# A change to a kernel

A Trainium2 kernel in raw Bass for eight cores. Each change is traced through the code before it is run; then its result is given, and at the end why.

## The inputs

From the reference program:

~~~python
D_MODEL = 1024
BATCH = 4
SEQ = 8192
DEPTH = 2
DEC_BATCH = 8
DEC_SEQ = 32
PAST_LEN = 1024
CHUNK = 64
EPS = 1e-6
N_HEADS = 16
N_KV_HEADS = 2
GROUP = N_HEADS // N_KV_HEADS
HEAD_DIM = 64
WINDOW = 128
WINDOW_CHUNKS = WINDOW // CHUNK
ATTN_WIDTH = N_HEADS * HEAD_DIM
KV_WIDTH = N_KV_HEADS * HEAD_DIM
POOL_WINDOWS = (2, 4, 8, 16)
POOL_GROUPS = 4
POOL_GROUP_WIDTH = D_MODEL // 8
POOL_WIDTH = POOL_GROUPS * POOL_GROUP_WIDTH
POOL_STATE = 16 - 1
SGU_LEN = 128
SGU_GROUPS = 4
SGU_GROUP_WIDTH = D_MODEL // 8
SGU_WIDTH = SGU_GROUPS * SGU_GROUP_WIDTH
N_BRANCH = 3
Q_END = ATTN_WIDTH
K_END = Q_END + KV_WIDTH
V_END = K_END + KV_WIDTH
POOL_END = V_END + POOL_WIDTH
SU_END = POOL_END + SGU_WIDTH
SV_END = SU_END + SGU_WIDTH
N_IN = SV_END + N_BRANCH * D_MODEL
IN_SPLITS = (Q_END, K_END, V_END, POOL_END, SU_END, SV_END)
D_FF = 2816
CONV_W = 3
kernel_name = "chunk_causal_hybrid_gated_encoder_step"
def setup_inputs(seed: int = 0) -> dict:
    key = jax.random.key(seed)
    ks = jax.random.split(key, 28)
    def nrm(k, shape, scale):
        return jax.random.normal(k, shape, jnp.float32) * scale
    win_cache = min(WINDOW, PAST_LEN)
    return {
        "x_prompt": nrm(ks[0], (BATCH, SEQ, D_MODEL), 1.0),
        "x_sample": nrm(ks[1], (DEC_BATCH, DEC_SEQ, D_MODEL), 1.0),
        "c_prompt": nrm(ks[2], (BATCH, D_MODEL), 1.0),
        "c_sample": nrm(ks[3], (DEC_BATCH, D_MODEL), 1.0),
        "cache_k_win": nrm(ks[4], (DEPTH, DEC_BATCH, win_cache, N_KV_HEADS, HEAD_DIM), 1.0),
        "cache_v_win": nrm(ks[5], (DEPTH, DEC_BATCH, win_cache, N_KV_HEADS, HEAD_DIM), 1.0),
        "state_pool": nrm(ks[6], (DEPTH, DEC_BATCH, POOL_STATE, POOL_WIDTH), 1.0),
        "state_ffn_conv": nrm(ks[7], (DEPTH, DEC_BATCH, CONV_W - 1, D_FF), 1.0),
        "norm1_g": 1.0 + nrm(ks[8], (DEPTH, D_MODEL), 0.05),
        "norm2_g": 1.0 + nrm(ks[9], (DEPTH, D_MODEL), 0.05),
        "w_ada": nrm(ks[10], (DEPTH, D_MODEL, 6 * D_MODEL), 0.5 * D_MODEL ** -0.5),
        "b_ada": nrm(ks[11], (DEPTH, 6 * D_MODEL), 0.02),
        "w_in": nrm(ks[12], (DEPTH, D_MODEL, N_IN), D_MODEL ** -0.5),
        "attn_sink": nrm(ks[13], (DEPTH, N_HEADS), 0.5),
        "w_o_attn": nrm(ks[14], (DEPTH, ATTN_WIDTH, D_MODEL), ATTN_WIDTH ** -0.5),
        "pool_w": nrm(ks[15], (DEPTH, POOL_GROUPS, POOL_GROUP_WIDTH, POOL_GROUP_WIDTH), POOL_GROUP_WIDTH ** -0.5),
        "pool_scale": 1.0 + nrm(ks[16], (DEPTH, POOL_WIDTH), 0.1),
        "w_o_pool": nrm(ks[17], (DEPTH, POOL_WIDTH, D_MODEL), POOL_WIDTH ** -0.5),
        "sgu_norm_g": 1.0 + nrm(ks[18], (DEPTH, SGU_WIDTH), 0.05),
        "sgu_w": nrm(ks[19], (DEPTH, SGU_GROUPS, SGU_LEN, SGU_LEN), SGU_LEN ** -0.5),
        "sgu_b": 1.0 + nrm(ks[20], (DEPTH, SGU_GROUPS, SGU_LEN), 0.1),
        "w_o_sgu": nrm(ks[21], (DEPTH, SGU_WIDTH, D_MODEL), SGU_WIDTH ** -0.5),
        "w_out": nrm(ks[22], (DEPTH, D_MODEL, D_MODEL), D_MODEL ** -0.5),
        "ffn_w_up": nrm(ks[23], (DEPTH, D_MODEL, 2 * D_FF), D_MODEL ** -0.5),
        "ffn_conv_w": nrm(ks[24], (DEPTH, CONV_W, D_FF), CONV_W ** -0.5),
        "ffn_conv_b": nrm(ks[25], (DEPTH, D_FF), 0.02),
        "ffn_w_down": nrm(ks[26], (DEPTH, D_FF, D_MODEL), D_FF ** -0.5),
        "final_norm_g": 1.0 + nrm(ks[27], (D_MODEL,), 0.05),
    }
~~~

## The kernel

This version passes the check below. Parts that the changes do not touch are left out, as marked.

~~~python
import numpy as np
from contextlib import ExitStack
import concourse.bass as bass
import concourse.mybir as mybir
from concourse.bass_utils import run_bass_kernel_spmd
F32 = mybir.dt.float32
BF16 = mybir.dt.bfloat16
AF = mybir.ActivationFunctionType
ALU = mybir.AluOpType
D = 1024
KT = 8
DFF = 2816
FT = 22
EPS = 1e-6
HALO = 384
HALF = 4096
NTOK = HALO + HALF
NTILES = 9
NBUF = 4
S_N1G, S_N2G, S_PSC, S_CW, S_CB, S_BADA, S_SINK, S_SNG, S_SGB = 0, 8, 16, 20, 86, 108, 156, 172, 176
NS = 688
KINDS = ([("sv", 0, 4096), ("q", 0, 4096), ("q", 1, 4096), ("kv", 0, 2048), ("pu", 0, 4096), ("su", 0, 4096)]
         + [("gate", i, 3072) for i in range(8)] + [("wo", i, 4096) for i in range(4)] + [("wout", i, 4096) for i in range(2)]
         + [("up", i, 4096) for i in range(11)] + [("down", i, 2816) for i in range(8)])
ROW = {k[:2]: n for n, k in enumerate(KINDS)}
WIDTH = {k[:2]: k[2] for k in KINDS}
ITEMS = [(0, 0)]
for _t in range(1, NTILES):
    ITEMS += [(_t, 0), (_t - 1, 1)]
ITEMS.append((NTILES - 1, 1))
NI = len(ITEMS)
# ... lines 32 to 39 left out
class Banks:
    def __init__(self):
        self.full = [Sig("full%d" % b) for b in range(8)]
        self.free = [Sig("free%d" % b) for b in range(8)]
        self.again()
    def again(self):
        self.turn, self.bank, self.before, self.tenants, self.now = 0, {}, {}, [[] for _ in range(8)], [None] * 8
    def take(self, key, b=None, wide=1):
        if b is None:
            b = self.turn % 8
            self.turn += 1
        self.bank[key] = b
        self.before[key] = [k for k in self.now[b:b + wide] if k is not None]
# ... lines 53 to 64 left out
    def then_inc(self, sig, key, by=1):
        if sig.name[:4] == "free":
            self.lets[key] = self.lets.get(key, 0) + 1
        else:
            sig.up(key, by)
        if self.raw is not None:
            self.raw.then_inc(sig.h, by)
# ... lines 72 to 74 left out
    def wait_ge(self, sig, key):
        if self.raw is None:
            return
        v = sig.at[key]
        if self.met.get(sig.name, 0) < v:
            self.met[sig.name] = v
            self.raw.wait_ge(sig.h, v)
    def matmul(self, out, l, r, start, stop):
        return Ins(self.raw and self.raw.matmul(out, lhsT=l, rhs=r, start=start, stop=stop), self.lets)
    def activation(self, **kw):
        return Ins(self.raw and self.raw.activation(**kw), self.lets)
# ... lines 86 to 99 left out
class Seg:
    def __init__(self, kind, c0, n, r):
        self.kind, self.c0, self.n, self.r = kind, c0, n, r
        self.cs = slice(c0, c0 + n)
def prompt_cols(t):
    return HALO if t == 0 else 512
# ... lines 106 to 112 stand in the diff
    return out + ([Seg("S", HALO, 32, 1)] if t == 0 else [])
def span(i, what):
    return slice(first(i, what), cols(ITEMS[i][0]))
def blocks(i):
    t = ITEMS[i][0]
    out = [(c // 128, c, 128) for c in range(first(i, "mix"), prompt_cols(t), 128)]
    return out + ([(HALO // 128, HALO, 32)] if t == 0 else [])
def key_blocks(i):
    t = ITEMS[i][0]
# ... lines 122 to 127 stand in the diff
    if i == 0 and kind == "up":
        return 1, g
    if i == 1 and (kind, g) == ("gate", 0):
        return 1, 11
    return None
def build_program():
    nc = bass.Bass("TRN2", target_bir_lowering=False)
    st = ExitStack()
    def din(name, shape):
        return nc.dram_tensor(name, list(shape), F32, kind="ExternalInput").ap()
    def dout(name, shape):
        return nc.dram_tensor(name, list(shape), F32, kind="ExternalOutput").ap()
    xTp = din("xTp", [D, NTOK])
    xTs = din("xTs", [D, 32])
    cT_d = din("cT", [128, KT, 2])
# ... lines 143 to 146 left out
    fng_d = din("fng", [128, KT])
# ... lines 148 to 173 left out
    XT = [sb("xT%d" % i, [128, KT, 512], F32) for i in range(3)]
    HT = [sb("hT%d" % i, [128, KT, 512], BF16) for i in range(2)]
    qT = sb("qT", [128, KT, 512], BF16)
    yaT = sb("yaT", [128, KT, 512], BF16)
# ... lines 178 to 191 left out
    vn = sb("vn", [128, 4, 512], BF16)
# ... lines 193 to 195 left out
    acc = [sb("acc%d" % i, [128, 512], F32) for i in range(4)]
# ... lines 197 to 200 left out
    fng = sb("fng", [128, KT], F32)
# ... lines 202 to 208 left out
    cT = sb("cT", [128, KT, 2], F32)
    scT = sb("scT", [128, KT, 2], BF16)
    modT = [sb("modT%d" % l, [128, 48, 2], F32) for l in range(2)]
    s1 = [sb("s1_%d" % l, [128, KT, 2], F32) for l in range(2)]
    s2 = [sb("s2_%d" % l, [128, KT, 2], F32) for l in range(2)]
    g1h = [sb("g1h_%d" % l, [128, KT, 2], F32) for l in range(2)]
    es = [sb("es%d" % l, [128, 16], F32) for l in range(2)]
    ss4 = sb("ss4", [128, 8], F32)
# ... lines 217 to 223 left out
    psum = st.enter_context(nc.psum_tensor("ps", [128, 8, 512], F32))
    sguw_f = acc[0][:, :].rearrange("p (g i) -> p g i", g=4)
    sgumask = acc[1][:, 0:128]
    ps = Banks()
# ... lines 228 to 233 left out
    SC, SQ, RSTD, H, RS, SSQ, LN, AB, ACC0, GELU, PUIN, ES = [Sig(n) for n in (
        "silu_c", "squares", "rstd", "h", "rs4", "ss4", "act_step", "ab", "acc0", "gelu_a", "pool_state_in", "exp_sink")]
    INIT, MOD, NT, FIN, SQF, DT, VN, SS0, PU, SGU, PM, M, APV, ACC, ROWS, STEP = [Sig(n) for n in (
        "constants", "mod", "norm_tmp", "y_rows", "squares_f", "d", "vn", "ss4_zero", "pool_kept", "sgu", "p_masked",
        "merged", "a_kept", "acc", "rows", "dve_step")]
    signals = (W + XIN + OUT + ps.full + ps.free + [LD, LDS, LDG, LDC, SGW, SNGR, YOUT, SC, SQ, RSTD, H, RS, SSQ, LN, AB, ACC0, GELU, PUIN,
# ... lines 240 to 242 left out
    def evicted(key):
        return ps.free[ps.bank[key]], key
    groups = [("ada", 0, g) for g in range(4)]
    def queue(i, kind, n):
        for g in range(n):
            groups.append((i, kind, g))
# ... lines 249 to 256 stand in the diff
            for d2 in range(2):
                groups.append((i, "gate", 2 * m + d2))
# ... lines 259 to 264 stand in the diff
        queue(i, "up", 11)
        queue(i, "down", 8)
    place = {key: n for n, key in enumerate(groups)}
    used = {}
    def pe_program(e):
        def bank(key, b=None, wide=1):
            b = ps.take(key, b, wide)
            for k in ps.before[key]:
                e.wait_ge(*evicted(k))
            return psum[:, b, :], ps.full[b]
        def group(key, k):
            n = place[key]
            e.wait_ge(W[n % NBUF], n)
            return wbuf[n % NBUF][:, 0:WIDTH[key[1:]]].rearrange("p (k c) -> p k c", k=k)
        def done(gkey, said):
            used[place[gkey]] = said
            after = ada_after(*gkey)
            if after:
                mod_group(*after)
        def mod_group(l, g):
# ... lines 285 to 287 left out
            wv = wbuf[n % NBUF][:].rearrange("p (k c) -> p k c", k=8)
            pb, full = bank(key)
            e.wait_ge(SC, 0)
            for f4 in range(4):
                for k in range(KT):
# ... lines 293 to 302 stand in the diff
                    e.wait_ge(SQF, (i, k))
                    src = G if i < NI - 1 else HT[0]
                else:
                    e.wait_ge(SQ, (i, w, k))
                    src = HT[i % 2]
                ins = e.matmul(pb[:, cs], ones_bf[:], src[:, k, cs], k == 0, k == KT - 1)
            ins.then_inc(full, key)
        def proj(i, key, wv, col0, what, w):
            pb, full = bank(key)
            cs = span(i, what)
            for k in range(KT):
                e.wait_ge(H, (i, w, k))
                ins = e.matmul(pb[:, cs], wv[:, k, col0:col0 + 128], HT[i % 2][:, k, cs], k == 0, k == KT - 1)
            ins.then_inc(full, key)
            return full, key
        def rows(i, key, c0, n, wv, cs):
            pb, full = bank(key)
            for k in range(KT):
# ... lines 321 to 337 stand in the diff
                        said = proj(j, (j, "q", gq * 4 + f4), wv, f4 * 128, "mix", 1)
                    done((j, "q", gq), said)
            if j >= 1:
                norm(j - 1, 2)
            if j >= 2 and ITEMS[j - 2][1] == 1:
                norm(j - 2, "f")
            if j < NI:
                wv = group((j, "kv", 0), 8)
                said = proj(j, (j, "k"), wv, 0, "in", 1)
                pb, full = bank((j, "v"))
                for b in key_blocks(j):
                    for k in range(KT):
                        ins = e.matmul(pb[:, b * 128:(b + 1) * 128], HT[j % 2][:, k, b * 128:(b + 1) * 128], wv[:, k, 128:256],
                                       k == 0, k == KT - 1)
                ins.then_inc(full, (j, "v"))
                said = full, (j, "v")
                if sample or last:
                    said = rows(j, (j, "kvrows"), HALO if sample else nP - 128, 32 if sample else 128, wv, slice(0, 256))
                done((j, "kv", 0), said)
                wv = group((j, "pu", 0), 8)
                for g4 in range(4):
                    said = proj(j, (j, "pu", g4), wv, g4 * 128, "in", 1)
                if sample or last:
                    said = rows(j, (j, "purows"), HALO if sample else nP - 32, 32, wv, slice(0, 512))
                done((j, "pu", 0), said)
                wv = group((j, "su", 0), 8)
                for g4 in range(4):
                    said = proj(j, (j, "su", g4), wv, g4 * 128, "mix", 1)
                done((j, "su", 0), said)
        def pool_map(j, gi, b=None):
            t, l = ITEMS[j]
            cs = span(j, "mix")
            e.wait_ge(LDG, "all")
            pb, full = bank((j, "pool", gi), b)
            e.wait_ge(DT, (j, gi))
            if t == 0:
                e.wait_ge(DT, (j, "s", gi))
            e.matmul(pb[:, cs], poolw[l][:, gi, :], dT[:, gi, cs], True, True).then_inc(full, (j, "pool", gi))
        def gate_sum(j, g4, b=None):
            l = ITEMS[j][1]
            e.wait_ge(INIT, ("sguw", 1))
            e.wait_ge(VN, (j, blocks(j)[-1][0]))
            pb, full = bank((j, "sgu", g4), b)
            for b, c0, n in blocks(j):
                ins = e.matmul(pb[:, c0:c0 + n], vn[0:n, b, g4 * 128:(g4 + 1) * 128], sguw[l][0:n, g4, 0:n], True, True)
            ins.then_inc(full, (j, "sgu", g4))
# ... lines 384 to 389 stand in the diff
                    for br in range(3):
                        said = proj(i, (i, "gate", br, dt_), wv, br * 128, "mix", 1)
                    done((i, "gate", dt_), said)
                if m == 0:
                    e.wait_ge(*evicted((i, "pool", 3)))
                    e.wait_ge(SGU, (i, 3))
                    e.wait_ge(*evicted((i, "t", len(steps(i)) - 1)))
                wb = group((i, "wo", m), 1)[:, 0, :]
# ... lines 398 to 400 left out
                for d2 in range(2):
                    dt_ = 2 * m + d2
                    for what, wk, src, nk in (("oa", wa, yaT, 8), ("op", wp, dT, 4), ("og", wg, uuT, 4)):
                        pb, full = bank((i, what, dt_))
                        for k in range(nk):
                            ins = e.matmul(pb[:, cs], wk[:, k, d2 * 128:(d2 + 1) * 128], src[:, k, cs], k == 0, k == nk - 1)
                        ins.then_inc(full, (i, what, dt_))
# ... lines 408 to 413 stand in the diff
                    dt_ = gq * 4 + f4
                    pb, full = bank((i, "out", dt_))
                    for k in range(KT):
                        e.wait_ge(M, (i, k))
                        ins = e.matmul(pb[:, cs], wv[:, k, f4 * 128:(f4 + 1) * 128], qT[:, k, cs], k == 0, k == KT - 1)
                    ins.then_inc(full, (i, "out", dt_))
# ... lines 420 to 425 stand in the diff
                    proj(i, (i, "a", 2 * j + fi), wv, fi * 128, "ff", 2)
                    said = proj(i, (i, "b", 2 * j + fi), wv, 256 + fi * 128, "ff", 2)
# ... lines 428 to 438 stand in the diff
            done((i, "down", dt_), (full, (i, "down", dt_)))
        def scores(j, r):
            t, l = ITEMS[j]
            c0, nq, hh = steps(j)[r]
            sb_ = [bank((j, "s", r, g), 2 * g, 2) for g in range(2)]
            for kb in range(2):
                for g in range(2):
                    rows_ = slice(64 * g, 64 * g + 64)
                    if nq == 128:
                        kk, nk = KK[l][rows_, c0 + 128 * kb:c0 + 128 * kb + 128], 128
                    elif kb == 0:
# ... lines 450 to 452 left out
                    ins = e.matmul(psum[0:nk, 2 * g + kb, 0:4 * nq], kk, qT[rows_, 4 * hh:4 * hh + 4, c0:c0 + nq], True, True)
                    if kb == 1:
                        ins.then_inc(sb_[g][1], (j, "s", r, g))
        def values(j, r):
            t, l = ITEMS[j]
            c0, nq, hh = steps(j)[r]
            _, full = bank((j, "o", r), 4, 2)
            for g in range(2):
                e.wait_ge(PM, (j, r, g))
                for x in range(4):
                    for kb in range(2):
                        if nq == 128:
                            vv, nk = VV[l][:, c0 // 128 + kb, g, 0:65], 128
                        elif kb == 0:
                            vv, nk = VVc[l][:, g, 0:65], 128
                        else:
                            vv, nk = VVs[:, g, 0:65], 32
                        ins = e.matmul(psum[0:nq, 4 + g, 65 * x:65 * x + 65], P[g][0:nk, 512 * kb + x * nq:512 * kb + (x + 1) * nq], vv,
                                       kb == 0, kb == 1)
# ... lines 472 to 478 stand in the diff
            ins.then_inc(full, (j, "t", r))
        def both(i):
            j = i + 1
            n = len(steps(j)) if j < NI else 0
# ... lines 483 to 486 left out
                if ITEMS[j][0] == 0:
                    e.wait_ge(*evicted((j, "kvrows")))
                e.wait_ge(LDG, "all")
                e.wait_ge(INIT, "rest")
# ... lines 491 to 514 stand in the diff
            gate_sum(0, g4)
        both(-1)
        for i in range(NI):
            merge(i)
            project(i + 1)
            up(i)
            both(i)
        norm(NI - 1, "f")
    outs = []
    for j in range(NI + 1):
        if j < NI and ITEMS[j][0] in (0, NTILES - 1):
            outs += [(j, what) for what in (["osgu"] if ITEMS[j][0] == 0 else []) + ["kvrows", "purows"]]
        if j and ITEMS[j - 1][0] in (0, NTILES - 1):
            outs += [(j - 1, "arows", g) for g in range(11)]
    ROWSLOT = {key: n % 2 for n, key in enumerate(outs)}
    def act_program(e):
        def psum_of(key):
            b = ps.bank[key]
            e.wait_ge(ps.full[b], key)
            return psum[:, b, :], ps.free[b]
        def x_ready(i, w, k):
# ... lines 536 to 538 left out
            elif l == 0:
                e.wait_ge(XIN[t % 3], t)
            else:
                e.wait_ge(*evicted((IDX[t, 0], "down", k)))
        def square(i, w, k):
            cs = span(i, "in" if w == 1 else "ff")
            x_ready(i, w, k)
            e.activation(out=HT[i % 2][:, k, cs], in_=XT[ITEMS[i][0] % 3][:, k, cs], func=AF.Square).then_inc(SQ, (i, w, k))
        def root(i, w):
            cs = span(i, {1: "in", 2: "ff", "f": "y"}[w])
            r, key = rstd[w == 2], (i, "n", w)
            pb, free = psum_of(key)
            done = [f for f in range(i - 2 if w == 1 else i) if ITEMS[f][1] == 1]
            if w != 2 and done:
                e.wait_ge(FIN, (done[-1], 7))
            e.activation(out=r[:, cs], in_=pb[:, cs], func=AF.Ln, bias=epsb[:, 0:1], scale=1.0 / D).then_inc(free, key)
            e.wait_ge(free, key)
            e.activation(out=r[:, cs], in_=r[:, cs], func=AF.Exp, scale=-0.5).then_inc(RSTD, (i, w))
        def shift(i, w, k):
            l = ITEMS[i][1]
            e.wait_ge(MOD, (l, "A" if w == 1 else "B"))
            e.wait_ge(NT, (i, w, k))
            for sg in segs(i, "in" if w == 1 else "ff"):
                ins = e.activation(out=HT[i % 2][:, k, sg.cs], in_=acc[k % 4][:, sg.cs], func=AF.Identity,
                                   bias=modT[l][:, (0 if w == 1 else 24) + k, sg.r:sg.r + 1])
            ins.then_inc(H, (i, w, k))
        def project(j):
            if j < NI:
                t, l = ITEMS[j]
# ... lines 568 to 583 stand in the diff
                    pb, free = psum_of((j, "q", f))
                    e.activation(out=qT[:, f, cs], in_=pb[:, cs], func=AF.Copy, scale=0.125).then_inc(free, (j, "q", f))
                e.wait_ge(SSQ, (j, places[-1][0]))
                e.activation(out=rs4[:, 0:4], in_=ss4[:, 0:4], func=AF.Ln, bias=epsb[:, 0:1], scale=1.0 / 512).then_inc(LN, (j, "rs"))
                e.wait_ge(LN, (j, "rs"))
                e.activation(out=rs4[:, 0:4], in_=rs4[:, 0:4], func=AF.Exp, scale=-0.5).then_inc(RS, j)
            if j >= 1:
                root(j - 1, 2)
            if j >= 2 and ITEMS[j - 2][1] == 1:
                root(j - 2, "f")
# ... lines 594 to 602 left out
            for s in range(4):
                if j >= 1:
                    shift(j - 1, 2, 2 * s)
                    shift(j - 1, 2, 2 * s + 1)
                if j < NI:
                    pb, free = psum_of((j, "pu", s))
                    ki = first(j, "in")
                    ins = e.activation(out=puTb[:, s, 16 + ki:16 + nP], in_=pb[:, ki:nP], func=AF.Copy)
                    if sample:
                        ins = e.activation(out=puTs[l][:, s, 16:48], in_=pb[:, HALO:HALO + 32], func=AF.Copy)
                    ins.then_inc(free, (j, "pu", s))
            if j < NI:
                for g4 in range(4):
                    pb, free = psum_of((j, "su", g4))
                    e.activation(out=uuT[:, g4, cs], in_=pb[:, cs], func=AF.Gelu_apprx_tanh).then_inc(free, (j, "su", g4))
        def pooled(j, gi):
            l = ITEMS[j][1]
            cs = span(j, "mix")
            pb, free = psum_of((j, "pool", gi))
            e.activation(out=dT[:, gi, cs], in_=pb[:, cs], func=AF.Copy, scale=sm[l][:, S_PSC + gi:S_PSC + gi + 1]).then_inc(
                free, (j, "pool", gi))
        def merge(i):
            cs = span(i, "mix")
            if i == NI - 2:
                for k in range(KT):
                    square(NI - 1, 1, k)
            for m in range(4):
                for dt_ in (2 * m, 2 * m + 1):
# ... lines 631 to 645 stand in the diff
            cb = sm[l][:, S_CB:S_CB + 22]
            parts = segs(i, "ff")
            soon = t in (0, NTILES - 1)
            def gelu(f):
                for sg in parts:
                    e.wait_ge(ACC, (i, f, sg.kind))
                    ins = e.activation(out=acc[f % 4][:, sg.cs], in_=acc[f % 4][:, sg.cs], func=AF.Gelu_apprx_tanh, bias=cb[:, f:f + 1])
                ins.then_inc(GELU, (i, f))
            e.wait_ge(M, (i, 7))
            if i + 1 < NI:
                e.wait_ge(VN, (i + 1, blocks(i + 1)[-1][0]))
            for f in range(FT):
                if f >= 2:
                    e.wait_ge(ACC, (i, f - 2, parts[-1].kind))
                if f >= 4:
                    e.wait_ge(*evicted((i, "b", f - 4)))
                pa, free = psum_of((i, "a", f))
                if f == 0 and t:
                    e.wait_ge(APV, (IDX[t - 1, l], FT - 1))
                for sg in parts:
                    a0 = 0 if sg.kind == "P" else 388
                    if sg.kind == "S":
                        e.wait_ge(LDS, "all")
                    prev = aprev[l] if sg.kind == "P" else aprev_s[l]
                    e.activation(out=ab[f % 2][:, a0:a0 + 2], in_=prev[:, f, :], func=AF.Copy).then_inc(LN, (i, f, sg.kind))
# ... lines 671 to 674 left out
                    else:
                        ins.then_inc(AB, (i, f, sg.kind))
                        e.wait_ge(AB, (i, f, sg.kind))
                    e.activation(out=acc[f % 4][:, sg.cs], in_=ab[f % 2][:, a0:a0 + sg.n], func=AF.Copy,
                                 scale=cw[:, f, 0:1]).then_inc(ACC0, (i, f, sg.kind))
                if soon:
                    gelu(f)
                elif f >= 1:
# ... lines 683 to 685 left out
        def exps(j, r):
            c0, nq, hh = steps(j)[r]
            for g in range(2):
                key = (j, "s", r, g)
                b = ps.bank[key]
                e.wait_ge(ps.full[b], key)
                if r:
                    e.wait_ge(ps.full[4], (j, "o", r - 1))
# ... lines 694 to 698 left out
                ins.then_inc(ps.free[b], key)
        def turned(j, r):
            c0, nq, hh = steps(j)[r]
            pb, free = psum_of((j, "t", r))
            e.activation(out=yaT[:, 4 * hh:4 * hh + 4, c0:c0 + nq], in_=pb[:, 0:4 * nq].rearrange("p (x q) -> p x q", x=4),
                         func=AF.Copy).then_inc(free, (j, "t", r))
        def both(i):
# ... lines 706 to 711 stand in the diff
                if n and i >= 0 and r < 4:
# ... lines 713 to 723 stand in the diff
        e.wait_ge(LD, "all")
        e.activation(out=scT[:], in_=cT[:], func=AF.Silu).then_inc(SC, 0)
        for l in range(2):
            e.activation(out=es[l][:], in_=sm[l][:, S_SINK:S_SINK + 16], func=AF.Exp).then_inc(ES, l)
        e.wait_ge(INIT, "ones")
        for k in range(KT):
            square(0, 1, k)
        root(0, 1)
        for k in range(KT):
            shift(0, 1, k)
# ... lines 734 to 742 left out
        root(NI - 1, "f")
    def dve_program(e):
# ... lines 745 to 749 left out
        def psum_of(key):
            b = ps.bank[key]
            e.wait_ge(ps.full[b], key)
            return psum[:, b, :], ps.free[b]
        def scaled(i, w, k):
            t, l = ITEMS[i]
            e.wait_ge(RSTD, (i, w))
            if k >= 4:
                e.wait_ge(H, (i, w, k - 4))
            for sg in segs(i, "in" if w == 1 else "ff"):
                ins = e.scalar_tensor_tensor(out=acc[k % 4][:, sg.cs], in0=XT[t % 3][:, k, sg.cs], scalar=(s1 if w == 1 else s2)[l][:, k, sg.r:sg.r + 1],
                                             in1=rstd[w == 2][:, sg.cs], op0=ALU.mult, op1=ALU.mult)
            ins.then_inc(NT, (i, w, k))
        def squares_f(i):
# ... lines 764 to 767 left out
            for k in range(KT):
                e.wait_ge(*evicted((i, "down", k)))
                e.tensor_tensor(out=out[:, k, cs], in0=XT[t % 3][:, k, cs], in1=XT[t % 3][:, k, cs], op=ALU.mult).then_inc(SQF, (i, k))
        def final(i):
            t, cs = ITEMS[i][0], span(i, "y")
            e.wait_ge(RSTD, (i, "f"))
            for k in range(KT):
# ... lines 775 to 781 left out
        def leave(key, n, width):
            pb, free = psum_of(key)
            slot = row_slot(key)
            e.tensor_copy(out=slot[0:n, 0:width], in_=pb[0:n, 0:width]).then_inc(free, key)
        def mod(l, g):
            pb, free = psum_of(("ada", l, g))
# ... lines 788 to 803 left out
        def after(i, kind, g):
            m = ada_after(i, kind, g)
            if m:
                mod(*m)
        def windows(key, buf, n, c0, lo, head):
            for gi, w in enumerate((2, 4, 8, 16)):
                u = cur = buf[:, gi, :]
                at, width, turn = lo, 1, 0
                while width < w:
                    nb = wtmp[turn]
                    turn ^= 1
# ... lines 815 to 818 left out
                ins = e.scalar_tensor_tensor(out=dT[:, gi, c0 + lo:c0 + n], in0=cur[:, 16 + lo:16 + n], scalar=1.0 / w, in1=u[:, 16 + lo:16 + n],
                                             op0=ALU.mult, op1=ALU.subtract)
                if head:
                    tb = wtmp[turn]
                    settle(ins)
                    settle(e.tensor_tensor(out=tb[:, 0:16], in0=cur[:, 16:32], in1=poolinv[:, gi, :], op=ALU.mult))
                    ins = e.tensor_tensor(out=dT[:, gi, c0:c0 + 16], in0=tb[:, 0:16], in1=u[:, 16:32], op=ALU.subtract)
                ins.then_inc(DT, key + (gi,))
                e.wait_ge(DT, key + (gi,))
        def zero_sums(j):
            if j:
                e.wait_ge(RS, j - 1)
            e.memset(ss4[:], 0.0).then_inc(SS0, j)
        def project(j):
            if j >= 2 and ITEMS[j - 2][1] == 1:
                squares_f(j - 2)
            if j < NI:
                t, l = ITEMS[j]
                nP, sample, last = prompt_cols(t), t == 0, t == NTILES - 1
# ... lines 838 to 849 left out
                for b, c0, n in blocks(j):
                    e.tensor_scalar(out=vn[0:n, b, :], in0=acc[b][0:n, :], scalar1=rs4[0:n, b:b + 1], scalar2=None,
                                    op0=ALU.mult).then_inc(VN, (j, b))
                if sample:
                    slot = row_slot((j, "osgu"))
                    b = blocks(j)[-1][0]
                    e.wait_ge(SNGR, l)
                    e.scalar_tensor_tensor(out=slot[0:32, :], in0=acc[b][0:32, :], scalar=rs4[0:32, b:b + 1], in1=sngr[:, :], op0=ALU.mult,
                                           op1=ALU.mult).then_inc(ROWS, (j, "osgu"))
                    e.wait_ge(ROWS, (j, "osgu"))
                e.wait_ge(VN, (j, blocks(j)[-1][0]))
            if j >= 1:
                for k in range(KT):
                    scaled(j - 1, 2, k)
            if j < NI:
                pb, free = psum_of((j, "k"))
                ki = first(j, "in")
                ins = e.tensor_copy(out=KK[l][:, 128 + ki:128 + nP], in_=pb[:, ki:nP])
                if sample:
                    ins = e.tensor_copy(out=KKs[:], in_=pb[:, HALO:HALO + 32])
                ins.then_inc(free, (j, "k"))
                pb, free = psum_of((j, "v"))
# ... lines 872 to 874 left out
                if sample or last:
                    pb, free = psum_of((j, "kvrows"))
# ... lines 877 to 882 left out
                e.wait_ge(*evicted((j, "pu", 3)))
# ... lines 884 to 888 left out
                windows((j,), puTb, nP, 0, first(j, "mix"), t == 1)
                if sample:
                    windows((j, "s"), puTs[l], 32, HALO, 0, False)
            if j >= 2 and ITEMS[j - 2][1] == 1:
                final(j - 2)
        def gate_sum(j, g4):
            t, l = ITEMS[j]
            sgb = sm[l][:, S_SGB:S_SGB + 512].rearrange("p (g i) -> p g i", g=4)
            cs = span(j, "mix")
            pb, free = psum_of((j, "sgu", g4))
            gain = sm[l][:, S_SNG + g4:S_SNG + g4 + 1]
            out = acc[g4]
            sg = segs(j, "mix")[0]
            nblk = sg.n // 128
            ins = e.scalar_tensor_tensor(out=out[:, sg.cs].rearrange("p (b i) -> p b i", i=128), in0=pb[:, sg.cs].rearrange("p (b i) -> p b i", i=128),
                                         scalar=gain, in1=sgb[:, g4, :].unsqueeze(1).to_broadcast([128, nblk, 128]), op0=ALU.mult, op1=ALU.add)
            if t == 0:
                ins = e.scalar_tensor_tensor(out=out[:, HALO:HALO + 32], in0=pb[:, HALO:HALO + 32], scalar=gain, in1=sgb[:, g4, 0:32],
                                             op0=ALU.mult, op1=ALU.add)
            ins.then_inc(free, (j, "sgu", g4))
            e.wait_ge(free, (j, "sgu", g4))
            e.wait_ge(*evicted((j, "su", g4)))
            e.tensor_tensor(out=uuT[:, g4, cs], in0=out[:, cs], in1=uuT[:, g4, cs], op=ALU.mult).then_inc(SGU, (j, g4))
# ... lines 912 to 917 stand in the diff
                for dt_ in (2 * m, 2 * m + 1):
                    t1, t2 = ab[0], ab[1]
                    if dt_:
                        e.wait_ge(M, (i, dt_ - 1))
                    for what, br, out in (("oa", 0, t1), ("op", 1, t2)):
                        pb, free = psum_of((i, what, dt_))
                        e.wait_ge(*evicted((i, "gate", br, dt_)))
                        e.scalar_tensor_tensor(out=out[:, cs], in0=G[:, 8 * br + dt_, cs], scalar=1.0, in1=pb[:, cs], op0=ALU.add,
                                               op1=ALU.mult).then_inc(free, (i, what, dt_))
                    e.wait_ge(free, (i, "op", dt_))
                    settle(e.tensor_tensor(out=t1[:, cs], in0=t1[:, cs], in1=t2[:, cs], op=ALU.add))
                    pb, free = psum_of((i, "og", dt_))
                    e.wait_ge(*evicted((i, "gate", 2, dt_)))
                    e.scalar_tensor_tensor(out=t2[:, cs], in0=G[:, 16 + dt_, cs], scalar=1.0, in1=pb[:, cs], op0=ALU.add,
# ... lines 932 to 945 stand in the diff
                    ins = e.scalar_tensor_tensor(out=XT[t % 3][:, dt_, sg.cs], in0=pb[:, sg.cs], scalar=g1h[l][:, dt_, sg.r:sg.r + 1],
                                                 in1=XT[t % 3][:, dt_, sg.cs], op0=ALU.mult, op1=ALU.add)
                ins.then_inc(free, (i, "out", dt_))
        def up(i):
            t, l = ITEMS[i]
            cw = sm[l][:, S_CW:S_CW + 66].rearrange("p (f j) -> p f j", j=3)
            cs, parts, soon = span(i, "ff"), segs(i, "ff"), t in (0, NTILES - 1)
            def times_b(f):
                pb, free = psum_of((i, "b", f))
                e.wait_ge(GELU, (i, f))
                e.tensor_tensor(out=G[:, f, cs], in0=acc[f % 4][:, cs], in1=pb[:, cs], op=ALU.mult).then_inc(free, (i, "b", f))
            for f in range(FT):
                for sg in parts:
                    a = ab[f % 2][:, (0 if sg.kind == "P" else 388):]
                    av = acc[f % 4][:, sg.cs]
                    e.wait_ge(ACC0, (i, f, sg.kind))
                    if sg.kind == "P":
# ... lines 963 to 968 left out
                    e.scalar_tensor_tensor(out=av, in0=a[:, 2:2 + sg.n], scalar=cw[:, f, 2:3], in1=av, op0=ALU.mult,
                                           op1=ALU.add).then_inc(ACC, (i, f, sg.kind))
                if soon:
                    times_b(f)
                elif f >= 1:
# ... lines 974 to 980 left out
        def mask(j, r):
            c0, nq, hh = steps(j)[r]
# ... lines 983 to 992 left out
                ins.then_inc(PM, (j, r, g))
        def divide(j, r):
            l = ITEMS[j][1]
            c0, nq, hh = steps(j)[r]
# ... lines 997 to 1003 stand in the diff
            settle(e.tensor_tensor(out=dv, in0=o[:, :, :, 64], in1=ev, op=ALU.add))
            settle(e.reciprocal(den[r % 2][0:nq, :], den[r % 2][0:nq, :]))
            e.tensor_tensor(out=yn[r % 2][0:nq, :].rearrange("p (x g d) -> p g x d", x=4, g=2), in0=o[:, :, :, 0:64],
                            in1=dv.unsqueeze(3).to_broadcast([nq, 2, 4, 64]), op=ALU.mult).then_inc(ps.free[4], key)
        def both(i):
            j = i + 1
            n = len(steps(j)) if j < NI else 0
            for r in range(max(n, 8 if i >= 0 else 0)):
                if r < n:
                    mask(j, r)
                if n and i >= 0 and 4 <= r < 8:
                    gate_sum(j, r - 4)
                if i >= 0 and r < 8:
                    t, l = ITEMS[i]
                    pb, free = psum_of((i, "down", r))
                    for sg in segs(i, "ff"):
                        ins = e.scalar_tensor_tensor(out=XT[t % 3][:, r, sg.cs], in0=pb[:, sg.cs], scalar=modT[l][:, 40 + r, sg.r:sg.r + 1],
                                                     in1=XT[t % 3][:, r, sg.cs], op0=ALU.mult, op1=ALU.add)
                    ins.then_inc(free, (i, "down", r))
# ... lines 1023 to 1047 left out
        for k in range(KT):
            scaled(0, 1, k)
        zero_sums(0)
        project(0)
        for g4 in range(4):
            gate_sum(0, g4)
# ... lines 1054 to 1082 left out
    def sp_program(e):
        xview = xTp.rearrange("(k p) t -> p k t", p=128)
        def load_x(t):
            if t == 0:
                e.dma_start(out=XT[0][:, :, 0:HALO], in_=xview[:, :, 0:HALO]).then_inc(XIN[0], "halo", 16)
                e.dma_start(out=XT[0][:, :, HALO:HALO + 32], in_=xTs.rearrange("(k p) t -> p k t", p=128)).then_inc(XIN[0], 0, 16)
            else:
                c0 = HALO + (t - 1) * 512
                e.dma_start(out=XT[t % 3][:, :, 0:512], in_=xview[:, :, c0:c0 + 512]).then_inc(XIN[t % 3], t, 16)
        def store_y(i):
            t = ITEMS[i][0]
            e.wait_ge(FIN, (i, 7))
            if t == 0:
                e.dma_start(out=ysT_d.rearrange("(k p) t -> p k t", p=128), in_=XT[0][:, :, HALO:HALO + 32]).then_inc(YOUT, t, 16)
            else:
                c0 = (t - 1) * 512
                e.dma_start(out=yT_d.rearrange("(k p) t -> p k t", p=128)[:, :, c0:c0 + 512], in_=XT[t % 3][:, :, 0:512]).then_inc(
                    YOUT, t, 16)
        def store(key):
            j, what = key[0], key[1]
            t, l = ITEMS[j]
            slot, o = rowb[outs.index(key) % 2], OUT[outs.index(key) % 2]
            if what == "osgu":
# ... lines 1106 to 1109 left out
            if what == "kvrows":
# ... lines 1111 to 1113 left out
            elif what == "purows":
# ... lines 1115 to 1139 left out
        for key in outs:
# ... lines 1141 to 1144 left out
        for j in range(1, NI + 1):
# ... lines 1146 to 1148 left out
            if j >= 2 and ITEMS[j - 2][1] == 1:
                t = ITEMS[j - 2][0]
                store_y(j - 2)
                if t + 3 < NTILES:
# ... lines 1153 to 1158 left out
        e.wait_ge(YOUT, NTILES - 1)
# ... lines 1160 to 1162 left out
    def walk(raws):
        ps.again()
# ... lines 1165 to 1169 left out
    ps.count(lets)
    ps.again()
# ... lines 1172 to 1186 left out
def _weights(inp):
# ... lines 1188 to 1190 left out
    for l in range(2):
# ... lines 1192 to 1201 left out
        for kind, i, width in KINDS:
            if kind == "q":
                w = _km(wq[:, i * 512:(i + 1) * 512], 8, 512)
            elif kind == "kv":
                w = _km(w_in[:, 1024:1280], 8, 256)
            elif kind in ("pu", "su", "sv"):
                c0 = {"pu": 1280, "su": 1792, "sv": 2304}[kind]
                w = _km(w_in[:, c0:c0 + 512], 8, 512)
            elif kind == "gate":
                w = _km(np.concatenate([w_in[:, 2816 + 1024 * br + 128 * i:2816 + 1024 * br + 128 * (i + 1)] for br in range(3)], axis=1), 8, 384)
            elif kind == "wo":
                cs = slice(i * 256, (i + 1) * 256)
                w = np.concatenate([_km(woa[:, cs], 8, 256), _km(wop[:, cs], 4, 256), _km(wos[:, cs], 4, 256)], axis=1)
            elif kind == "wout":
                w = _km(wout[:, i * 512:(i + 1) * 512], 8, 512)
            elif kind == "up":
# ... lines 1218 to 1220 left out
            wl[l, ROW[kind, i], :, 0:width] = w
# ... lines 1222 to 1330 left out
~~~

## The check

Each version is built for the chip and then run in the instruction-level simulator with its race detector on. The run must end, and the outputs must be finite and agree with the reference within bounds. A version can fail by a data race, a semaphore race, a deadlock, NaN or inf, wrong values, a read of memory that it has not written, or a refusal by the build. The simulator fills memory that was never written with NaN and refuses most reads of bytes that still belong to an earlier tile.

## Change 1, to the kernel above

~~~diff
--- before.py
+++ after.py
@@ -106,7 +106,10 @@
 def cols(t):
     return HALO + 32 if t == 0 else 512
 def first(i, what):
-    return 0
+    t, l = ITEMS[i]
+    if t:
+        return 0
+    return {"in": (0, 128), "mix": (128, 256), "ff": (128, HALO - 32), "y": (HALO, HALO)}[what][l]
 def segs(i, what):
     t, c0 = ITEMS[i][0], first(i, what)
     out = [Seg("P", c0, prompt_cols(t) - c0, 0)]
@@ -122,6 +125,10 @@
     return range(first(i, "in") // 128, prompt_cols(t) // 128)
 def steps(i):
     return [(c0, n, hh) for _, c0, n in blocks(i) for hh in range(2)]
+def early(j, m):
+    if j == NI - 1:
+        return range(8) if m == 2 else range(0)
+    return (range(0, 3), range(3, 6), range(6, 8), range(0))[m]
 def ada_after(i, kind, g):
     if i == 0 and kind == "gate":
         return 0, 4 + g
@@ -249,8 +256,9 @@
             if ada_after(i, kind, g):
                 groups.append(("ada",) + ada_after(i, kind, g))
     def queue_in(i):
-        for kind, n in (("sv", 1), ("q", 2), ("kv", 1), ("pu", 1), ("su", 1)):
+        for kind, n in (("q", 2), ("kv", 1), ("pu", 1), ("su", 1)):
             queue(i, kind, n)
+    queue(0, "sv", 1)
     queue_in(0)
     for i in range(NI):
         for m in range(4):
@@ -259,6 +267,8 @@
                 if ada_after(i, "gate", 2 * m + d2):
                     groups.append(("ada",) + ada_after(i, "gate", 2 * m + d2))
             groups.append((i, "wo", m))
+        if i + 1 < NI:
+            queue(i + 1, "sv", 1)
         queue(i, "wout", 2)
         if i + 1 < NI:
             queue_in(i + 1)
@@ -293,10 +303,10 @@
                     ins = e.matmul(pb[:, 2 * f4:2 * f4 + 2], wv[:, k, f4 * 128:(f4 + 1) * 128], scT[:, k, :], k == 0, k == KT - 1)
             ins.then_inc(full, key)
             used[place[key]] = (full, key)
-        def norm(i, w):
+        def norm(i, w, b=None):
             what = {1: "in", 2: "ff", "f": "y"}[w]
             key, cs = (i, "n", w), span(i, what)
-            pb, full = bank(key)
+            pb, full = bank(key, b)
             e.wait_ge(INIT, "ones")
             for k in range(KT):
                 if w == "f":
@@ -321,17 +331,18 @@
                 ins = e.matmul(pb[0:n, 0:cs.stop - cs.start], HT[i % 2][:, k, c0:c0 + n], wv[:, k, cs], k == 0, k == KT - 1)
             ins.then_inc(full, key)
             return full, key
+        def gate_rows(j):
+            wv = group((j, "sv", 0), 8)
+            for k in range(KT):
+                e.wait_ge(H, (j, 1, k))
+            for b, c0, n in blocks(j):
+                said = rows(j, (j, "sv", b), c0, n, wv, slice(0, 512))
+            done((j, "sv", 0), said)
         def project(j):
             if j < NI:
                 t, l = ITEMS[j]
                 sample, last = t == 0, t == NTILES - 1
                 nP = prompt_cols(t)
-                wv = group((j, "sv", 0), 8)
-                for k in range(KT):
-                    e.wait_ge(H, (j, 1, k))
-                for b, c0, n in blocks(j):
-                    said = rows(j, (j, "sv", b), c0, n, wv, slice(0, 512))
-                done((j, "sv", 0), said)
                 for gq in range(2):
                     wv = group((j, "q", gq), 8)
                     for f4 in range(4):
@@ -384,6 +395,7 @@
         def merge(i):
             l = ITEMS[i][1]
             cs = span(i, "mix")
+            ps.turn = 1
             for m in range(4):
                 for dt_ in (2 * m, 2 * m + 1):
                     wv = group((i, "gate", dt_), 8)
@@ -408,6 +420,8 @@
                 done((i, "wo", m), (full, (i, "og", 2 * m + 1)))
                 if i == NI - 2 and m == 1:
                     norm(NI - 1, 1)
+            if i + 1 < NI:
+                gate_rows(i + 1)
             for gq in range(2):
                 wv = group((i, "wout", gq), 8)
                 for f4 in range(4):
@@ -420,6 +434,7 @@
                 done((i, "wout", gq), (full, (i, "out", dt_)))
         def up(i):
             t, l = ITEMS[i]
+            ps.turn = 8 - (55 if t in (0, NTILES - 1) else 44) % 8
             for j in range(11):
                 wv = group((i, "up", j), 8)
                 for fi in range(2):
@@ -428,11 +443,15 @@
                 if t in (0, NTILES - 1):
                     said = rows(i, (i, "arows", j), HALO if t == 0 else 480, 32, wv, slice(0, 256))
                 done((i, "up", j), said)
-        def down(i, dt_):
+        def down(i, dt_, between):
             wv = group((i, "down", dt_), FT)
-            pb, full = bank((i, "down", dt_), 6)
+            pb, full = bank((i, "down", dt_), 7)
             cs = span(i, "ff")
             for f in range(FT):
+                if f == 11 and between and dt_ < 4:
+                    pool_map(i + 1, dt_, 4)
+                elif f == 11 and between:
+                    gate_sum(i + 1, dt_ - 4, 4)
                 e.wait_ge(*evicted((i, "b", f)))
                 ins = e.matmul(pb[:, cs], wv[:, f, :], G[:, f, cs], f == 0, f == FT - 1)
             ins.then_inc(full, (i, "down", dt_))
@@ -472,7 +491,7 @@
             ins.then_inc(full, (j, "o", r))
         def turn(j, r):
             c0, nq, hh = steps(j)[r]
-            pb, full = bank((j, "t", r), 7)
+            pb, full = bank((j, "t", r), 6)
             e.wait_ge(*evicted((j, "o", r)))
             for x in range(4):
                 ins = e.matmul(pb[:, x * nq:(x + 1) * nq], yn[r % 2][0:nq, 128 * x:128 * x + 128], ident[0:nq, 0:nq], True, True)
@@ -491,24 +510,20 @@
             for r in range(max(n, 8 if i >= 0 else 0)):
                 if r < n:
                     scores(j, r)
-                if n and i >= 0 and r < 8:
-                    if r < 4:
-                        pool_map(j, r, 7)
-                    else:
-                        gate_sum(j, r - 4, 7)
                 if i >= 0 and r < 8:
-                    down(i, r)
+                    down(i, r, n)
                 if r < n:
                     values(j, r)
                 if 1 <= r <= n:
                     turn(j, r - 1)
+            if i + 2 < NI - 1:
+                norm(i + 2, 1, 0)
             if n and n == max(n, 8 if i >= 0 else 0):
                 turn(j, n - 1)
-            if i + 2 < NI - 1:
-                norm(i + 2, 1)
         for g in range(4):
             mod_group(0, g)
         norm(0, 1)
+        gate_rows(0)
         project(0)
         for g4 in range(4):
             pool_map(0, g4)
@@ -568,16 +583,14 @@
                 nP, sample = prompt_cols(t), t == 0
                 e.wait_ge(SS0, j)
             places = blocks(j) if j < NI else []
-            for s in range(4):
-                if j >= 1:
-                    square(j - 1, 2, 2 * s)
-                    square(j - 1, 2, 2 * s + 1)
-                if s < len(places):
-                    b, c0, n = places[s]
-                    pb, free = psum_of((j, "sv", b))
-                    e.activation(out=acc[b][0:n, :], in_=pb[0:n, :], func=AF.Gelu_apprx_tanh).then_inc(free, (j, "sv", b))
-                    e.wait_ge(free, (j, "sv", b))
-                    e.activation(out=vn[0:n, b, :], in_=acc[b][0:n, :], func=AF.Square, accum_out=ss4[0:n, b:b + 1]).then_inc(SSQ, (j, b))
+            for b, c0, n in places:
+                pb, free = psum_of((j, "sv", b))
+                e.activation(out=acc[b][0:n, :], in_=pb[0:n, :], func=AF.Gelu_apprx_tanh).then_inc(free, (j, "sv", b))
+                e.wait_ge(free, (j, "sv", b))
+                e.activation(out=vn[0:n, b, :], in_=acc[b][0:n, :], func=AF.Square, accum_out=ss4[0:n, b:b + 1]).then_inc(SSQ, (j, b))
+            if j >= 1:
+                for k in range(KT):
+                    square(j - 1, 2, k)
             if j < NI:
                 cs = span(j, "mix")
                 for f in range(KT):
@@ -631,15 +644,11 @@
                     for br in range(3):
                         pb, free = psum_of((i, "gate", br, dt_))
                         e.activation(out=G[:, 8 * br + dt_, cs], in_=pb[:, cs], func=AF.Tanh, scale=0.5).then_inc(free, (i, "gate", br, dt_))
-                if i == NI - 2:
-                    if m == 1:
-                        root(NI - 1, 1)
-                    if m > 1:
-                        for k in range(4 * m - 8, 4 * m - 4):
-                            shift(NI - 1, 1, k)
-                elif i + 1 < NI:
-                    shift(i + 1, 1, 2 * m)
-                    shift(i + 1, 1, 2 * m + 1)
+                if i == NI - 2 and m == 1:
+                    root(NI - 1, 1)
+                if i + 1 < NI:
+                    for k in early(i + 1, m):
+                        shift(i + 1, 1, k)
         def up(i):
             t, l = ITEMS[i]
             cw = sm[l][:, S_CW:S_CW + 66].rearrange("p (f j) -> p f j", j=3)
@@ -706,6 +715,7 @@
             j = i + 1
             n = len(steps(j)) if j < NI else 0
             left = list(range(KT)) if i + 2 < NI - 1 else []
+            size = max(n, 8 if i >= 0 else 0)
             for r in range(max(n, 8 if i >= 0 else 0)):
                 if r < n:
                     exps(j, r)
@@ -713,11 +723,11 @@
                     pooled(j, r)
                 if 1 <= r <= n:
                     turned(j, r - 1)
-                if left:
-                    square(i + 2, 1, left.pop(0))
+                for k in left[2 * r - 2:2 * r] if r else []:
+                    square(i + 2, 1, k)
             if n and n == max(n, 8 if i >= 0 else 0):
                 turned(j, n - 1)
-            for k in left:
+            for k in left[max(0, 2 * size - 2):]:
                 square(i + 2, 1, k)
             if i + 2 < NI - 1:
                 root(i + 2, 1)
@@ -912,6 +922,8 @@
         def merge(i):
             t, l = ITEMS[i]
             cs = span(i, "mix")
+            if i + 1 < NI:
+                zero_sums(i + 1)
             for m in range(4):
                 for dt_ in (2 * m, 2 * m + 1):
                     after(i, "gate", dt_)
@@ -932,14 +944,9 @@
                                            op1=ALU.mult).then_inc(free, (i, "og", dt_))
                     e.wait_ge(free, (i, "og", dt_))
                     e.tensor_tensor(out=qT[:, dt_, cs], in0=t1[:, cs], in1=t2[:, cs], op=ALU.add).then_inc(M, (i, dt_))
-                if i == NI - 2 and m > 1:
-                    for k in range(4 * m - 8, 4 * m - 4):
-                        scaled(NI - 1, 1, k)
-                if i + 2 < NI:
-                    scaled(i + 1, 1, 2 * m)
-                    scaled(i + 1, 1, 2 * m + 1)
-            if i + 1 < NI:
-                zero_sums(i + 1)
+                if i + 1 < NI:
+                    for k in early(i + 1, m):
+                        scaled(i + 1, 1, k)
             for dt_ in range(KT):
                 pb, free = psum_of((i, "out", dt_))
                 for sg in segs(i, "mix"):
@@ -997,7 +1004,7 @@
             key = (j, "o", r)
             e.wait_ge(ps.full[4], key)
             if r >= 2:
-                e.wait_ge(ps.full[7], (j, "t", r - 2))
+                e.wait_ge(ps.full[6], (j, "t", r - 2))
             o = psum[0:nq, 4:6, 0:260].rearrange("p g (x c) -> p g x c", c=65)
             dv = den[r % 2][0:nq, :].rearrange("p (g x) -> p g x", g=2)
             ev = es[l][0:nq, :].rearrange("p (g h x) -> p g h x", g=2, h=2)[:, :, hh, :]
~~~

### Trace

1. The hunks, in order.
 - `first`: for tile 0, start columns in 0/128, mix 128/256, ff 128/352, y 384/384 (layer 0/1). This narrows `span`, `segs`, `blocks`, `key_blocks` and `steps`.
 - `early(j, m)`: which k of the next item are scaled and shifted in merge step m.
 - `groups`: "sv" is queued after the "wo" groups and before "wout"; item 0's stands before `queue_in(0)`. This touches the `wbuf` slots.
 - PE `norm` takes an optional bank; `gate_rows` is split out of `project`; `merge` sets `ps.turn = 1` and `up` sets `ps.turn`.
 - PE `down`: bank 6 becomes 7, with `pool_map` or `gate_sum` on bank 4 at f == 11. `turn`: bank 7 becomes 6. `norm(i + 2, 1, 0)` moves before the last `turn`.
 - ACT `project`: all sv work comes before the squares. `merge`: `early`. `both`: two squares per step from r = 1.
 - DVE `merge`: `zero_sums` at the front, `early`; `divide` waits on `ps.full[6]`.

2. `first`. Do the narrowed ranges leave a read of unwritten columns? Item 0 is (0,0): "in" covers 0 to 415, and "mix" covers 128 to 415, so `blocks(0)` = (1,128), (2,256), (3,384 with 32 columns) and `steps(0)` has 6 entries. Item 2 is (0,1): "in" starts at 128, which is where layer 0's "ff" output starts. Its blocks are (2,256) and (3,384), so it has 4 steps. "ff" then starts at 352 and "y" at 384. Window sums from 128 or 256 reach back at most 15 columns, into columns that "in" covers. The printed consumers stay in range.

3. `groups` against use. PE takes gate and wo groups in `merge`, then `gate_rows(i + 1)`, then wout, then q, kv, pu, su. The queue has sv after the "wo" groups, then wout, then `queue_in`. At the start the order is four "ada" groups, then sv, then q. The orders agree.

4. `early` on both engines. For ordinary j, m = 0, 1, 2 gives k 0–2, 3–5, 6–7. For j = 17, m = 2 gives all eight, after the root at m = 1. DVE `scaled` for k >= 4 waits `H` of k - 4. With m = 1 and k = 4 that is H of 0, shifted by ACT at m = 0. With m = 2 and k = 7 it is H of 3, shifted at m = 1. With j = 17, all eight follow each other on both engines, and H of 0 needs only NT of 0. `gate_rows(i + 1)` waits for all H after m = 3, so all exist. This closes.

5. `zero_sums` moved forward. Its `e.wait_ge(RS, j - 1)` is met after ACT's exp for item j - 1, which follows ACT's read of `ss4`. It precedes the `SS0` wait of ACT `project(j)`. This closes.

6. sv before the squares on ACT. ACT waits for the sv banks, which PE fills before wout. The squares wait for evicted "out" tiles, which DVE frees in `merge`, before its `project`. PE's wout may reuse sv banks, and ACT frees those first. No cycle arises. `vn` is overwritten only after PE's full count for sv of item j, and PE's earlier `gate_sum` comes before that in its queue; the PSUM page of the Trainium skill says matmuls complete in program order.

7. Bank 4 shared by "o", "pool" and "sgu". Pool r waits `evicted` of o(r-1), and o(r) waits `evicted` of pool r through `ps.before`. So increments of `free[4]` by ACT and by DVE alternate through PE waits. `exps(r)` waits `ps.full[4]` at o(r-1), which only PE raises. The place of `divide` in DVE's loop is left out; if it ends iteration r, sgu at r = 4 finds o(3) freed. The printed banks are otherwise disjoint: scores 0–3, o 4–5, t 6, down 7.

8. ACT `both` squares. `for k in left[2 * r - 2:2 * r] if r else []` gives r = 1: k 0, 1; r = 2: k 2, 3; r = 3: k 4, 5; r = 4: k 6, 7. With size 6 or 8 the tail `left[max(0, 2 * size - 2):]` is empty, so each k comes once. Does every square find its input ready at the new, earlier place? `x_ready` ends in `e.wait_ge(*evicted((IDX[t, 0], "down", k)))` for a layer-1 item.
 - For most items, (t,0) stands at 2t - 1 and (t,1) at 2t + 2, three apart. The down of (t,0) ended one `both` earlier.
 - For tile 0, (0,0) is item 0 and (0,1) is item 2, only two apart. In `both(0)`, i + 2 = 2, so the squares of item 2 wait for down tiles of item 0, which that same `both(0)` produces.

9. `both(0)` by hand. Here j = 1, tile 1 has four blocks, n = 8, and NI = 18, so `left` holds eight entries.
 - r = 0: ACT does exps(0) and pooled(0), with no square. DVE masks step 0 and evicts down 0.
 - r = 1: ACT does exps(1), pooled(1), turned(0), then squares 0 and 1. Square 1 needs down 1 evicted. DVE's iteration 1 does mask(1), which has its exps, then evicts down 1. This passes.
 - r = 2: ACT does exps(2), pooled(2), turned(1), then squares 2 and 3. Square 2 needs down 2, which DVE evicts in iteration 2. Square 3 needs `free[7]` at the count of (0, "down", 3).
 - That count is raised only in DVE's iteration r = 3, by `ins.then_inc(free, (i, "down", r))`, which stands after `mask(j, r)`.

10. Can DVE pass `mask(1, 3)` while ACT stands at square 3? The mask body is partly left out, but it ends in `then_inc(PM, (j, r, g))`, and `values` waits only for `PM` before it reads `P[g]`. So mask must follow the exponentials of step 3. `exps(1, 3)` is in ACT's iteration 3, behind square 3. The cycle is ACT square 3 → DVE down 3 eviction → DVE mask 3 → ACT exps 3 → ACT square 3. The Trainium skill's PSUM page calls the ScalarE and VectorE queues strict FIFO, so neither engine steps past its blocked instruction. The old text squared k = r at step r, so square 3 met down 3 after exps(3) had issued; the pairing removes that. The head lines of `x_ready` are left out, but item 2 has w = 1 and l = 1, and the printed `else` is the arm that suits it.

11. PE `norm(2, 1, 0)` also waits for all squares of item 2, so it cannot free ACT. The wait is a real data dependency: item 2 squares `XT[0]`, which DVE writes when it adds down of item 0.

12. Weighing. The layout, group order, sv move and bank changes close on the printed lines. The cycle of steps 9 and 10 does not depend on timing and comes at the first `both` with i >= 0. No printed access before it is unordered. The forecast is a deadlock in `both(0)`, with ACT waiting for down 3 and DVE waiting for exps 3.

Verdict before the run: it deadlocks (chance of passing: 4 in 100).

### Result

The version deadlocked.

~~~text
DeadlockException: Deadlock detected!
simulate(): machine quiescent with 5 timeline(s) still parked — deadlock:
  Core 0: DVE waits for ACT, ACT waits for DVE.
  Core 0: DVE is stuck at I-31131 (EventSemaphore, just before kernel.py:87): s_free0 (Sem117) is 33 and must be >= 34. ACT I-40683 (Activation, kernel.py:85) would add 1, but comes 4 instructions after I-40679, where ACT is stuck; 393 more instructions would add to it.
  Core 0: ACT is stuck at I-40679 (EventSemaphore, just before kernel.py:85): s_free7 (Sem124) is 26 and must be >= 27. DVE I-31137 (TensorScalarPtr, kernel.py:89) would add 1, but comes 6 instructions after I-31131, where DVE is stuck; 412 more instructions would add to it.
  Core 0: PL is stuck at I-47779 (EventSemaphore, just before kernel.py:99): s_full7 (Sem116) is 27 and must be >= 28. PE I-2796 (Matmult, kernel.py:83) would add 1, but comes 59 instructions after I-2737, where PE is stuck; 411 more instructions would add to it.
  Core 0: SP is stuck at I-49152 (EventSemaphore, just before kernel.py:99): s_rows (Sem158) is 1 and must be >= 2. DVE I-31388 (TensorScalarPtr, kernel.py:89) would add 1, but comes 257 instructions after I-31131, where DVE is stuck.
  Core 0: PE is stuck at I-2737 (EventSemaphore, just before kernel.py:83): s_free4 (Sem121) is 35 and must be >= 36. ACT I-40687 (Activation, kernel.py:85) would add 1, but comes 8 instructions after I-40679, where ACT is stuck; 533 more instructions would add to it.
~~~

## Trying a fix

Steps 9 and 10 found this fault. ACT, parked on `s_free7` at 26 of 27, is square 3 of item 2; DVE, parked on `s_free0` at 33 of 34, is `mask(1, 3)`. A repair that moves only the squares must keep square k no earlier than step k in `both(0)`, yet before the last `turned`, since PE now issues `norm` before the last `turn`.

~~~diff
--- before.py
+++ after.py
@@ -724,5 +724,5 @@
                 if 1 <= r <= n:
                     turned(j, r - 1)
-                for k in left[2 * r - 2:2 * r] if r else []:
+                for k in left[r:r + 1] if i == 0 else left[2 * r - 2:2 * r] if r else []:
                     square(i + 2, 1, k)
             if n and n == max(n, 8 if i >= 0 else 0):
~~~

In `both(0)` square r now follows `exps(1, r)`, so DVE can pass its mask and evict down r. All eight squares end in step 7, before `turned(1, 7)`, so PE's early norm on bank 0 can run. Other items keep the pairs: their inputs come from loads or an earlier `both`. The tail stays empty. The remaining risk is a later race or deadlock from the bank, range or sv changes, which the first fault hid; the printed lines show none. Chance of passing: 85 in 100.

The patched version passed the check.

The pass confirms that the cycle in `both(0)` is gone and that no later fault trips the check; the patched version was not run on a chip. The patch cures the fault. It gives up the pairing for item 2 only, whose squares run one per step again, from step 0. The bank, range and sv hunks passed together; none was tried alone.

## Why change 1 failed

Each engine meets its waits in program order, so a wait must not stand ahead of work that its own producer still needs. That comes from code and message. Before the change, `square(i + 2, 1, left.pop(0))` took k = r, after `exps(j, r)`. The PSUM page gives ScalarE and VectorE strict FIFO queues, so a chip would hang as well (not run).

The trace in hindsight. The forecast of the trace was right. Steps 8 to 10 decided it, and the message confirms the cycle. The patched version passed with the other hunks kept.

Step 4 is false in "H of 0 needs only NT of 0": `shift` also waits `MOD, (l, "A" if w == 1 else "B")`. Step 7 is false in "The printed banks are otherwise disjoint": `norm(i + 2, 1, 0)` shares bank 0 with the scores, and `ps.before` orders the two. Step 10 is false in "`values` waits only for `PM` before it reads `P[g]`": its `bank((j, "o", r), 4, 2)` first waits for the earlier tenants of banks 4 and 5. The inference about `mask` does not need that "only".

Step 10 inferred mask's wait from a partly omitted body; the `s_free0` line settles it. The `x_ready` arm is settled by `s_free7`. Step 6's wait of the w = 2 squares, and step 7's place of `divide`, rest on omitted lines.

To carry over. When one engine's work is batched ahead inside a loop shared with another engine, find the case where the producer runs in the same loop, here item 2 against item 0, and compare each wait's producing iteration with what the waiting engine still owes that iteration.
